# A change to a kernel

A Trainium2 kernel in Tile. Each change is traced through the code before it is run; then its result is given, and at the end why.

## The inputs

From the reference program:

~~~python
D_MODEL = 2048
BATCH = 1
SEQ = 512
DEPTH = 1
DEC_BATCH = 8
DEC_SEQ = 1
PAST_LEN = 2048
PAGE_SIZE = 128
N_META = 16
HEAD_DIM = 64
N_Q_HEADS = 16
N_KV_HEADS = 4
Q_PER_KV = N_Q_HEADS // N_KV_HEADS
ATTN_WIDTH = N_Q_HEADS * HEAD_DIM
KV_WIDTH = N_KV_HEADS * HEAD_DIM
WINDOW = 128
BLOCK = 128
ROPE_THETA = 10000.0
SSM_WIDTH = D_MODEL // 2
SSM_GROUP = 16
N_SSM_GROUPS = SSM_WIDTH // SSM_GROUP
SSM_STATE = 64
EPS = 1e-6
Q_END = ATTN_WIDTH
K_END = Q_END + KV_WIDTH
V_END = K_END + KV_WIDTH
ZA_END = V_END + ATTN_WIDTH
U_END = ZA_END + SSM_WIDTH
ZS_END = U_END + SSM_WIDTH
GA_END = ZS_END + D_MODEL
IN_WIDTH = GA_END + D_MODEL
IN_SPLITS = (Q_END, K_END, V_END, ZA_END, U_END, ZS_END, GA_END)
kernel_name = "hybrid_swa_sink_s5_meta_decode_step"
~~~

The reference program's inputs, by name, type and shape:

~~~text
x_prompt: float32 [1, 512, 2048]
x_sample: float32 [8, 1, 2048]
cache_win_k: float32 [1, 8, 128, 4, 64]
cache_win_v: float32 [1, 8, 128, 4, 64]
cache_meta_k: float32 [1, 8, 16, 4, 64]
cache_meta_v: float32 [1, 8, 16, 4, 64]
state_ssm_re: float32 [1, 8, 64, 64]
state_ssm_im: float32 [1, 8, 64, 64]
meta_tokens: float32 [16, 2048]
norm_gain: float32 [1, 2048]
w_in: float32 [1, 2048, 8704]
q_norm_gain: float32 [1, 64]
k_norm_gain: float32 [1, 64]
sinks: float32 [1, 16]
a_re: float32 [1, 64, 64]
a_im: float32 [1, 64, 64]
log_dt: float32 [1, 64]
b_re: float32 [1, 64, 64, 16]
b_im: float32 [1, 64, 64, 16]
c_re: float32 [1, 64, 16, 64]
c_im: float32 [1, 64, 16, 64]
d_skip: float32 [1, 1024]
w_glu: float32 [1, 1024, 1024]
b_glu: float32 [1, 1024]
w_attn_out: float32 [1, 1024, 2048]
w_ssm_out: float32 [1, 1024, 2048]
w_out: float32 [1, 2048, 2048]
~~~

## The kernel

This version passes the check below. Parts that the changes do not touch are left out, as marked.

~~~python
import math
from contextlib import ExitStack
import numpy as np
import concourse.bass as bass
import concourse.tile as tile
from concourse import mybir
F32 = mybir.dt.float32
F32R = mybir.dt.float32r
I32 = mybir.dt.int32
AF = mybir.ActivationFunctionType
ALU = mybir.AluOpType
AX = mybir.AxisListType
P = 128
L = 66
NB = 2
NC = 132
CH = 268
# ... lines 18 to 69 left out
        self.free, self.spots, self.at = [[f, 0] for f in flats], dict(spots), {}
# ... lines 71 to 76 left out
    def tile(self, shape, dt, name=None):
        n = int(np.prod(shape[1:]))
        if name not in self.at:
            spot = self.spots.get(name)
            if spot:
                base, o = spot
                if base not in self.at:
                    self.at[base] = self.take(self.spots[base, "size"])
                self.at[name] = self.at[base][:, o:]
            else:
                self.at[name] = self.take(n)
        t = self.at[name][:, 0:n]
        return shaped(t if dt == F32 else t.bitcast(dt), shape[1:])
def spots():
    r, o = {("early", "size"): 704, ("prod", "size"): 512, ("late", "size"): 192, ("pow", "size"): 192}, 0
    for nm, n in (("ex_c", 32), ("ex_k", 32), ("ex_r", 32), ("ex_q", 32), ("ex_i", 32), ("sc_n", 64), ("sc_k", 64), ("sc_r", 64),
                  ("sc_s", 64), ("sc_q", 64), ("f_g", 64), ("f_n", 32), ("st32", 32), ("st64", 64), ("m2", 32)):
# ... lines 94 to 96 left out
    for nm, o in (("c96_1", 0), ("c96_2", 192), ("ct1", 0), ("ct2", 256), ("fts", 0)):
        r[nm] = ("prod", o)
    for nm, o in (("Z", 0), ("zc", 64), ("zc2", 128)):
# ... lines 100 to 105 left out
    for nm, sh in KEPT:
# ... lines 107 to 111 left out
def ssm_prep(nc, K, tmp, psum, dram, R, ident, a_prm, later):
# ... lines 113 to 122 left out
    for _ in range(7):
# ... lines 124 to 199 left out
    def powers(tab, z, cnt, tag):
        v.memset(tab[:, 0, :, 0], 1.0)
        v.memset(tab[:, 1, :, 0], 0.0)
        zs = [z]
# ... lines 204 to 224 left out
    zs = yield from powers(T6, z, 6, "za")
# ... lines 226 to 236 left out
    for _ in range(8):
# ... lines 238 to 240 left out
    with later():
# ... lines 242 to 247 left out
    FD = dram.tile([8, 32, P], F32, name="FD")
# ... lines 249 to 269 left out
def ssm_consts(nc, pool, dram, R, D, ub, a_bT, a_bN, a_cT, e32, d_skip, later, free):
# ... lines 271 to 303 left out
    while not free():
# ... lines 305 to 328 left out
    with later():
# ... lines 330 to 338 left out
    kD = dram.tile([P, P], F32, name="kD4", bufs=2)
# ... lines 340 to 376 left out
def ssm_block(nc, pool, R, D, ub, y_out, later):
    v = nc.vector
    U, T = R["U"][ub % 2], R["T"][ub % 2]
    w = pool.tile([P, NB, 4, 2, L], F32, name="w", bufs=1)
    H = R["H"]
# ... lines 382 to 390 left out
    with later():
# ... lines 392 to 443 left out
    with later():
# ... lines 445 to 474 left out
def rsqrt_dve(nc, pool, out, v_, shape, tag, end="t", iters=3):
# ... lines 476 to 478 left out
    v.tensor_scalar(out=oi, in0=vi, scalar1=1, scalar2=None, op0=ALU.arith_shift_right)
    v.tensor_scalar(out=oi, in0=oi, scalar1=-1.0, scalar2=1597463007.0, op0=ALU.mult, op1=ALU.add)
    for _ in range(iters):
        v.tensor_tensor(out=t, in0=v_, in1=out, op=ALU.mult)
        v.scalar_tensor_tensor(out=t, in0=t, scalar=-0.5, in1=out, op0=ALU.mult, op1=ALU.mult)
        v.scalar_tensor_tensor(out=out, in0=t, scalar=1.5, in1=out, op0=ALU.add, op1=ALU.mult)
def sample_heads(nc, pool, dram, smc, idn, raw, rk, rq, ps, later):
    v = nc.vector
    x, sw, rb = (pool.tile([P, 12, 8], F32, name=n, bufs=1) for n in ("x12", "s12", "r12"))
    qs, kvs = (pool.tile([P, n, 8], F32, name=nm, bufs=1) for nm, n in (("qs", 8), ("kvs", 4)))
    for c in range(2):
        cols = slice(4 * c, 4 * c + 4)
        src, swap = (raw[:, k, :, c, 264:268].rearrange("n p j -> p n j") for k in range(2))
        nc.gpsimd.dma_start(out=x[:, :, cols], in_=src)
        for bl in (slice(0, 2), slice(4, 12)):
            nc.gpsimd.dma_start(out=sw[:, bl, cols], in_=swap[:, bl])
        for e in range(2):
            half = slice(64 * e, 64 * e + 64)
            for dst, r, w in ((rb[half, 4:12, cols], rq, 260), (rb[half, 0:2, cols], rk, CH)):
                s = r[e::2, c * w + w - 4:c * w + w]
                nc.gpsimd.dma_start(out=dst, in_=s.unsqueeze(0).to_broadcast([64] + list(s.shape)))
        yield 0.0
    for _ in range(6):
        yield None
    for dst, bl, n in ((qs, slice(4, 12), 0), (kvs[:, 0:2], slice(0, 2), 2)):
        v.tensor_scalar(out=dst, in0=x[:, bl], scalar1=smc[:, n:n + 1], scalar2=smc[:, 4:5], op0=ALU.mult, op1=ALU.mult)
        v.tensor_scalar(out=sw[:, bl], in0=sw[:, bl], scalar1=smc[:, n + 1:n + 2], scalar2=smc[:, 5:6], op0=ALU.mult,
                        op1=ALU.mult)
        v.tensor_tensor(out=dst, in0=dst, in1=sw[:, bl], op=ALU.add)
        v.tensor_tensor(out=dst, in0=dst, in1=rb[:, bl], op=ALU.mult)
    v.tensor_copy(out=kvs[:, 2:4], in_=x[:, 2:4])
    yield 2.0
    yield None
    with later():
        nc.tensor.transpose(out=ps[0:64, 0:128], in_=qs.rearrange("p b s -> p (b s)"), identity=idn)
        nc.tensor.transpose(out=ps[0:32, 128:256], in_=kvs.rearrange("p b s -> p (b s)"), identity=idn)
    yield 0.0
    yield None
    qt = pool.tile([64, P], F32, name="qt", bufs=1)
    kt = pool.tile([32, P], F32, name="kt", bufs=1)
    nc.scalar.copy(out=qt, in_=ps[0:64, 0:128])
    nc.scalar.copy(out=kt, in_=ps[0:32, 128:256])
    qD = dram.tile([8, 8, P], F32, name="qD")
    kD = dram.tile([2, 8, 2, P], F32, name="kD")
    for b in range(8):
        nc.gpsimd.dma_start(out=qD[:, b], in_=qt[8 * b:8 * b + 8])
    for i in range(2):
        for b in range(2):
            nc.gpsimd.dma_start(out=kD[i, :, b], in_=kt[16 * i + 8 * b:16 * i + 8 * b + 8])
# ... lines 528 to 534 stand in the diff
    for r in range(4):
        nc.gpsimd.dma_start(out=vn[r::4], in_=kD[1].rearrange("s b (e d) -> (s b e) d", e=2))
    NK, CK = 144, 9
    s = pool.tile([P, NK], F32, name="ssc", bufs=1)
    new = kD[0].rearrange("s b (e d) -> (s b e) d", e=2)
    def load_k(c):
        t = pool.tile([P, CK, 64], F32, name="cache", bufs=1)
        n = CK if c < 15 else CK - 1
        with later():
            nc.sync.dma_start(out=t[:, 0:n], in_=a_kc[:, c * CK:c * CK + n])
            if n < CK:
                for r in range(4):
                    nc.sync.dma_start(out=t[r::4, n], in_=new)
        return t
    def load_v(c):
        t = pool.tile([P, 4, NK - 1], F32, name="cache", bufs=1)
        with later():
            nc.sync.dma_start(out=t, in_=a_vc[:, 4 * c:4 * c + 4])
        return t
    def weighed(load, by, n, out):
        for c in range(16):
            t = load(c)
            yield 0.0
            for _ in range(CWAIT):
                yield None
            v.tensor_tensor(out=t, in0=t, in1=by, op=ALU.mult)
            v.tensor_reduce(out=out[:, c * n:(c + 1) * n], in_=t, axis=AX.X, op=ALU.add)
            yield 1.5
    yield from weighed(load_k, bc(qv, 1, CK), CK, s)
    m = pool.tile([P, 4], F32, name="m", bufs=1)
    v.tensor_reduce(out=m[:, 0:1], in_=s, axis=AX.X, op=ALU.max)
    v.scalar_tensor_tensor(out=m[:, 0:1], in0=m[:, 0:1], scalar=0.125, in1=sk, op0=ALU.mult, op1=ALU.max)
    v.tensor_scalar(out=m[:, 1:2], in0=m[:, 0:1], scalar1=-1.0, scalar2=None, op0=ALU.mult)
    yield 0.5
    nc.scalar.activation(out=s, in_=s, func=AF.Exp, bias=m[:, 1:2], scale=0.125, accum_out=m[:, 2:3])
    nc.scalar.activation(out=m[:, 3:4], in_=sk, func=AF.Exp, bias=m[:, 1:2])
    yield None
# ... lines 572 to 578 stand in the diff
    oD = dram.tile([P, 64], F32, name="oD")
    nc.gpsimd.dma_start(out=oD, in_=o)
    yield 0.5
    return oD
class Attn:
    def __init__(self, nc, pool, psum, dram, C, oT, gates, raw, rk, rq, later):
        self.nc, self.pool, self.psum, self.dram, self.C, self.oT = nc, pool, psum, dram, C, oT
# ... lines 586 to 595 left out
        self.held, self.later = None, later
    def load(self, i, W, row):
        nc, pool = self.nc, self.pool
        cs = slice(CH - W, CH)
        t = pool.tile([P, 2, 2, W], F32, name="sbw")
        for k in range(2):
            nc.sync.dma_start(out=t[:, k], in_=self.raw[i][k][:, :, cs])
        sb, sw = t[:, 0], t[:, 1]
        rb = pool.tile([P, 2 * W], F32, name="rb")
        for e in range(2):
            nc.sync.dma_start(out=rb[64 * e:64 * e + 64], in_=row(e).unsqueeze(0).to_broadcast([64, 2 * W]))
        return sb, sw, rb
    def load_q(self, kv):
        self.pre = [self.load(4 + n, 260, lambda h: self.rq[2 * n + h]) for n in (2 * kv, 2 * kv + 1)]
    def rope(self, parts, W, g, gs, blocks=False):
        v, C = self.nc.vector, self.C
        sb, sw, rb = parts
        cs = slice(CH - W, CH)
        v.scalar_tensor_tensor(out=sb, in0=sb, scalar=g, in1=C["cos"][:, :, cs], op0=ALU.mult, op1=ALU.mult)
        v.scalar_tensor_tensor(out=sw, in0=sw, scalar=gs, in1=C["sin"][:, :, cs], op0=ALU.mult, op1=ALU.mult)
        yield 1.2
        v.tensor_tensor(out=sb, in0=sb, in1=sw, op=ALU.add)
        rb = rb.rearrange("p (c w) -> p c w", c=2)
        if blocks:
            o = sw.rearrange("p c w -> p (c w)")[:, 0:512]
            for c in range(2):
                x, y = (t[:, c, 0:256].rearrange("p (s b i) -> p b s i", s=2, b=4) for t in (sb, rb))
                v.tensor_tensor(out=o.rearrange("p (b c s i) -> p c b s i", b=4, c=2, s=2)[:, c], in0=x, in1=y, op=ALU.mult)
            sb = o
        else:
            v.tensor_tensor(out=sb, in0=sb, in1=rb, op=ALU.mult)
        yield 1.3
        return sb
    def keys(self, k_out):
        nc, v = self.nc, self.nc.vector
        rows = [self.load(e, CH, lambda h: self.rk[2 * e + h]) for e in range(2)]
        yield None
        for e in range(2):
            sb = yield from self.rope(rows[e], CH, self.C["kg"], self.C["kgs"])
            nc.sync.dma_start(out=k_out[e], in_=sb)
            for h in range(2):
                kv, own = 2 * e + h, slice(64 * h, 64 * h + 64)
# ... lines 638 to 642 left out
                T = [sb[own, c, 8:264].rearrange("p (s b i) -> p b s i", s=2, b=4) for c in range(2)]
                KH, KL = self.KH[kv], self.KL[kv]
# ... lines 645 to 652 left out
    def values(self, e):
        nc, pool = self.nc, self.pool
        sb = pool.tile([P, 2, CH], F32, name="sv")
# ... lines 656 to 665 left out
        with self.later():
            ps, pm = (self.psum.tile([P, 512], F32, name=n) for n in ("tr", "wg"))
            for b in range(4):
                nc.tensor.transpose(out=ps[:, 128 * b:128 * b + 128], in_=vb[:, b], identity=self.C["idn"])
            nc.tensor.transpose(out=pm[0:64, 0:128], in_=mt.rearrange("p r c i -> p (r c i)"), identity=self.C["idn"])
# ... lines 671 to 674 left out
    def queries(self, kv):
        nc, v = self.nc, self.nc.vector
        for j in range(2):
            sb = yield from self.rope(self.pre[j], 260, self.C["qg"], self.C["qgs"], True)
            for h in range(2):
# ... lines 680 to 682 left out
                qv = q.rearrange("p b x -> p (b x)")
                nc.scalar.copy(out=qv[hi], in_=src)
                v.tensor_tensor(out=qv[lo], in0=src, in1=qv[hi].bitcast(F32), op=ALU.subtract)
                self.QT[(kv, 2 * j + h)] = q
                yield 0.7
    def scores(self, kv, b):
        nc, pool, v, C = self.nc, self.pool, self.nc.vector, self.C
        KH = self.KH[kv].rearrange("p b k -> p (b k)")
        KL = self.KL[kv].rearrange("p b k -> p (b k)")
        k0 = 144 * (b - 1) + 16 if b else 0
        S = pool.tile([P, 4, 145], F32, name="S")
        nc.gpsimd.tensor_copy(out=S[:, :, 144], in_=C["sink"][:, 4 * kv:4 * kv + 4])
        for j in range(2):
            ps = self.psum.tile([P, 2, 512], F32, name="aux")
            for e in range(2):
                q = self.QT[(kv, 2 * j + e)][:, b]
# ... lines 699 to 702 left out
            nc.scalar.copy(out=S[:, r, 0:144], in_=ps[:, :, off:off + 144])
            prev = ps[:, :, 0:128] if b else C["neg"].unsqueeze(2).to_broadcast([P, 2, P])
            v.copy_predicated(out=S[:, r, 16:144], mask=bc(C["mprev"], 1, 2), data=prev)
        return S
    def softmax(self, kv, S):
        nc, pool, v, C = self.nc, self.pool, self.nc.vector, self.C
        m = pool.tile([P, 4], F32, name="m")
        v.tensor_reduce(out=m, in_=S, axis=AX.X, op=ALU.max)
        v.tensor_scalar(out=m, in0=m, scalar1=-0.125, scalar2=None, op0=ALU.mult)
        den = pool.tile([P, 4], F32, name="den")
        for r in range(4):
            nc.scalar.activation(out=S[:, r], in_=S[:, r], func=AF.Exp, bias=m[:, r:r + 1], scale=0.125,
# ... lines 715 to 718 left out
        for r in range(4):
            nc.scalar.activation(out=Pn[:, r], in_=S[:, r, 16:144], func=AF.Copy, scale=den[:, r:r + 1])
        v.tensor_tensor(out=Pm, in0=S[:, :, 0:16], in1=bc(den, 2, 16), op=ALU.mult)
        return Pn, Pm
    def turn(self, kv, b, Pn, Pm):
        nc, pool, v, C = self.nc, self.pool, self.nc.vector, self.C
        ps, pv = (self.psum.tile([P, 512], F32, name=n) for n in ("tr", "wg"))
        for r in range(4):
            nc.tensor.transpose(out=ps[:, 128 * r:128 * r + 128], in_=Pn[:, r], identity=C["idn"])
        nc.tensor.transpose(out=pv[0:64, 256:384], in_=Pm.rearrange("p r k -> p (r k)"), identity=C["idn"])
        po = pool.tile([P, 4, P], F32, name="po", bufs=1)
        pt = ps.rearrange("p (r q) -> p r q", r=4)
        v.tensor_tensor(out=po, in0=pt, in1=bc(C["mown"], 1, 4), op=ALU.mult)
        for r in range(4):
            nc.scalar.activation(out=self.pm[0:64, r], in_=pv[0:64, 256:384], func=AF.Copy, scale=C["bd64"][:, r:r + 1])
        parts = [(self.D[kv][b], po), (self.Vm[:, 64 * kv:64 * kv + 64], self.pm)]
        if b:
            pp = pool.tile([P, 4, P], F32, name="pp", bufs=1)
            nc.scalar.copy(out=pp, in_=pt)
            parts.append((self.V[b - 1][:, 64 * kv:64 * kv + 64], pp))
        return pv, parts
    def weigh(self, kv, b, pv, parts):
# ... lines 741 to 745 left out
        for x in range(2):
            o, g = (t[:, :, 0:256].rearrange("p c (s b i) -> p b c s i", s=2, b=4)[:, b]
                    for t in (self.oT[:, 2 * kv + x], self.zr[:, x]))
            nc.vector.tensor_tensor(out=o, in0=pv[:, 128 * x:128 * x + 128].rearrange("p (c s i) -> p c s i", c=2, s=2),
                                    in1=g, op=ALU.mult)
    def gate(self, kv):
        self.zr = self.pool.tile([P, 2, 2, 260], F32, name="zr", bufs=1)
        self.nc.sync.dma_start(out=self.zr.rearrange("p x c w -> p x (c w)"),
                               in_=self.gates[2 * kv:2 * kv + 2].rearrange("x p w -> p x w"))
    def blocks(self, kv, last):
        for b in range(4):
            yield None
            if b == 1 and not last:
                self.load_q(kv + 1)
            with self.later():
                S = self.scores(kv, b)
            yield 0.8
            held, self.held = self.held, (kv, b)
            if held:
                with self.later():
                    parts = self.turn(*held, *self.P)
                yield 0.8
                yield None
                with self.later():
                    self.weigh(*held, *parts)
            if b == 0:
                self.gate(kv)
                ks = slice(64 * kv, 64 * kv + 64)
                dv = self.pool.tile([P, 3, 64], F32, name="dV", bufs=1)
                self.nc.vector.tensor_tensor(out=dv, in0=self.VV[:, 1:4, ks], in1=self.VV[:, 0:3, ks], op=ALU.subtract)
                self.D[kv] = [self.VV[:, 0, ks]] + [dv[:, i] for i in range(3)]
            self.P = self.softmax(kv, S)
            yield 1.2
        if last:
            yield None
            with self.later():
                parts = self.turn(*self.held, *self.P)
            yield 0.8
            yield None
            with self.later():
                self.weigh(*self.held, *parts)
    def sample(self, oD):
        nc, pool, v = self.nc, self.pool, self.nc.vector
        o = pool.tile([P, 2, 64], F32, name="o_s", bufs=1)
        for n in range(2):
            nc.gpsimd.dma_start(out=o[:, n], in_=oD)
        zs = pool.tile([P, 8, 2, 4], F32, name="zs", bufs=1)
        for c in range(2):
            nc.gpsimd.dma_start(out=zs[:, :, c], in_=self.gates[:, :, 260 * c + 256:260 * c + 260].rearrange("b p w -> p b w"))
        yield None
        yield None
        yield None
        ps = self.psum.tile([P, 2, 512], F32, name="aux")
        with self.later():
            nc.tensor.transpose(out=ps[:, 0, 0:128], in_=o.rearrange("p a d -> p (a d)"), identity=self.C["idn"])
        for e in range(2):
            part = slice(64 * e, 64 * e + 64)
            src = ps[part, 0, 0:128].rearrange("p (c j b e) -> p e b c j", c=2, j=4, e=2)[:, e]
            for c in range(2):
                v.scalar_tensor_tensor(out=self.oT[part, :, c, 256:260], in0=src[:, :, c], scalar=4.0, in1=zs[part, :, c],
                                       op0=ALU.mult, op1=ALU.mult)
        yield 0.0
NUNIT = 176
CWAIT = 2
GRAIN = 2
BUDGET = 6.4
GBUDGET = 0.4
BUDGET2, BUDGET3, BUDGET4 = 5.8, 3.2, 4.8
HIGH = 4000
NDELAY = 2
ATTC = (("kg", 1), ("kgs", 1), ("qg", 1), ("qgs", 1), ("mown", P), ("mprev", P), ("bd64", 4), ("sink", 16))
NXR = 10
# ... lines 818 to 824 stand in the diff
class Background:
    def __init__(self, tc, lanes=3):
        self.tc, self.after = tc, ()
        self.lanes = [[] for _ in range(lanes)]
        self.credit, self.fair, self.cap = 0.0, True, 3.0
    def add(self, gen, lane=0):
        self.lanes[lane].append(gen)
    def step(self, budget):
        self.credit = min(self.credit, self.cap) + budget
        ways = list(self.lanes)
        while any(ways) and self.credit > 0:
            for q in ways if self.fair else ways[:1]:
                if not q or self.credit <= 0:
                    continue
                try:
                    with ExitStack() as st:
                        for ins in self.after:
                            st.enter_context(self.tc.issue_after(ins))
# ... lines 843 to 851 left out
    def drain(self):
        while any(self.lanes):
            self.step(1e6)
        self.credit = 0.0
class Stream:
# ... lines 857 to 874 left out
    def fill(self, n):
        while self.made < min(self.limit, self.i + n):
# ... lines 877 to 882 left out
class Quads:
# ... lines 884 to 886 left out
    def __init__(self, tc, nc, w, first, n, pool, more_raw, more_parts):
        self.tc, self.nc, self.w, self.first, self.n, self.pool = tc, nc, w, first, n, pool
        self.more, self.fourth, self.mr, self.mp = None, None, more_raw, more_parts
        self.loaded, self.made, self.i = 0, 0, 0
        self.raw, self.parts = {}, {}
    def load(self, upto):
        while self.loaded < min(upto, 4 * self.n):
            k = self.loaded
            pool, bufs = (self.pool, 3) if k % (3 + self.mr) < 3 else (self.more, self.mr)
            if k == 3 and self.fourth:
                pool, bufs = self.fourth, 1
            if pool is None:
                return
            t = pool.tile([P, 8, P], F32, name="raw", bufs=bufs)
            with self.tc.high_priority(offset=HIGH):
                self.nc.sync.dma_start(out=t, in_=self.w[self.first + k])
            self.raw[k] = t
            self.loaded += 1
    def make(self, r):
        nc = self.nc
        q, s = divmod(r, 7)
        if self.LOADS[s] is not None:
            self.load(4 * q + self.LOADS[s] + 4)
# ... lines 910 to 912 left out
        pool, bufs = (self.pool, 3) if r % (3 + self.mp) < 3 else (self.more, self.mp)
# ... lines 914 to 925 left out
    def upto(self, n):
        while self.made < min(7 * self.n, n):
# ... lines 928 to 933 left out
def trunk(tc, A, O):
    nc = tc.nc
    v = nc.vector
    PS, DR = bass.MemoryType.PSUM, bass.MemoryType.DRAM
    st = ExitStack()
    ent = st.enter_context
    cst = ent(tc.tile_pool(name="cst", bufs=1))
    wp = ent(tc.tile_pool(name="wp", bufs=2))
    ev = ent(tc.tile_pool(name="ev", bufs=2))
    dram = ent(tc.tile_pool(name="dram", bufs=1, space=DR))
    auxc, mmc = (tc.tile_pool(name=n, bufs=b, space=PS) for n, b in (("auxp", 1), ("mmp", 2)))
    aux, mmp = auxc.__enter__(), mmc.__enter__()
    bg = Background(tc)
    bud, grain = [BUDGET], [4]
    ws = Stream(tc, nc, wp, A["w"])
    def const(name, pool=cst, dt=F32, bufs=None):
        t = pool.tile(list(A[name].shape), dt, name="k_" + name, bufs=bufs)
        nc.sync.dma_start(out=t, in_=A[name])
        return t
    R_ = cst.tile([P, 2, CH], F32, name="R")
    at = att = oT = orp = None
    gD = dram.tile([48, P, 520], F32, name="gD")
    yD = dram.tile([8, P, 520], F32, name="yD")
# ... lines 957 to 959 left out
    xn = tc.tile_pool(name="xn", bufs=1)
    xp = xn.__enter__()
# ... lines 962 to 967 left out
    def xk(t, kt, c, w0):
        if (kt % 2, c) == (0, 1):
            return quarter[id(t)][:, kt // 2, w0:CH]
        return t[:, kt // 2, (0, 1 + c)[kt % 2], w0:CH]
    def xkeep(kt, src, c):
        g = gain[:, kt:kt + 1]
        if c is None and kt % 2:
            dst = [(t[:, kt // 2, 1:3] for t in (xh, xl))]
            src = [src]
        else:
            cs = range(2) if c is None else (c,)
            dst = [[xk(t, kt, c, 0) for t in (xh, xl)] for c in cs]
            src = [src[:, c] for c in cs] if len(cs) > 1 else [src]
        dst = [list(d) for d in dst]
# ... lines 982 to 987 left out
    def mm(n, hi_of, lo_of, w0, budget=None, after=None, pool=None, name=None):
        ps = pool.tile([P, 2, 512], F32, name=name) if pool else mmp.tile([P, 2, 512], F32, name="mm")
        W = CH - w0
        for h in range(n):
            wh, wl = ws.get()
            for k in range(8):
                kt = 8 * h + k
                first, last = kt == 0, kt == 8 * n - 1
                for (wt, xo, f, l) in ((wh, hi_of, first, False), (wh, lo_of, False, False), (wl, hi_of, False, last)):
                    for c in range(2):
                        m = nc.tensor.matmul(ps[:, c, 0:W], lhsT=wt[:, k], rhs=xo(kt, c), start=f, stop=l)
                if k % grain[0] == grain[0] - 1:
                    bg.last = m.ins
                    bg.after = (ws.dve,) if at is not None else ()
                    bg.step((bud[0] if budget is None else budget) * grain[0] / 8)
# ... lines 1003 to 1011 left out
    nx = 0
    def xblock(**kw):
        nonlocal nx
        i, nx = XORDER[nx], nx + 1
# ... lines 1016 to 1028 left out
    with tc.tile_pool(name="xld", bufs=2, side="right") as xld:
# ... lines 1030 to 1032 left out
        for _ in range(NWARM):
            nc.tensor.matmul(wt[:, 0:P], lhsT=ones, rhs=ones, start=True, stop=True)
        acc = xld.tile([P, 2, CH], F32, name="acc", bufs=1)
        def square(kt):
            sq = acc if kt == 0 else xld.tile([P, 2, CH], F32, name="xsq")
            nc.scalar.activation(out=sq, in_=xrs[kt], func=AF.Square)
            if kt:
                v.tensor_tensor(out=acc, in0=acc, in1=sq, op=ALU.add)
        def keep(i, ps):
# ... lines 1042 to 1044 left out
            early.append((i, t[:, :, 0:260]))
        xrs, early = [], []
        NB0 = 3
        ps3 = [aux.tile([P, 2, 512], F32, name="aux")] + [mmp.tile([P, 2, 512], F32, name="mm") for _ in range(2)]
        gain = cst.tile([P, 16], F32, name="gain")
        pieces = {0: 1, 1: 1, 2: 2, 4: 4, 8: 4, 12: 4}
        for kt in range(16):
            xr = xld.tile([P, 2, CH], F32, name="xr", bufs=NXR)
            xrs.append(xr)
            nc.sync.dma_start(out=xr, in_=A["x"][:, kt])
            if kt == 0:
                nc.sync.dma_start(out=gain, in_=A["gain"])
            if kt % 8 == 0:
                first = ws.made
                w3 = [ws.tiles(first + j) if kt == 0 else ws.tiles(first + j, xld) for j in range(NB0)]
                ws.made = ws.i = first + NB0
            kp = xkeep(kt, xr, None)
            next(kp)
            for j in range(NB0):
                if kt in pieces:
                    ws.piece(first + j, w3[j], slice(kt % 8, kt % 8 + pieces[kt]))
            next(kp)
            for (_, wh, wl), ps in zip(w3, ps3):
                for (wt, xo, f, l) in ((wh, xh, kt == 0, False), (wh, xl, False, False), (wl, xh, False, kt == 15)):
                    for c in range(2):
                        nc.tensor.matmul(ps[:, c, 0:260], lhsT=wt[:, kt % 8], rhs=xk(xo, kt, c, 8), start=f, stop=l)
            if kt > 1:
                square(kt - 2)
# ... lines 1073 to 1077 left out
        idn = const("idn")
# ... lines 1079 to 1091 left out
        for i, t0, n in toks:
            dg = xld.tile([P, P], F32, name="dg")
            v.tensor_scalar(out=dg[0:n, 0:n], in0=idn[0:n, 0:n], scalar1=rt[0:n, i:i + 1], scalar2=None, op0=ALU.mult)
# ... lines 1095 to 1099 left out
        for i, t in early:
            evac(XORDER[i], t)
        nx = NB0 + 2
    C = {"idn": idn}
    e32, dsk, bglu, smc = const("e32"), const("dsk"), const("bglu"), const("smc")
    sp, Ds = None, {}
    ready, done, uDs = -1, 0, {}
    def ssm_sets():
        nonlocal ready
        for ub in range(8):
            Ds[ub] = {}
            yield from ssm_consts(nc, sp, dram, S, Ds[ub], ub, A["bT"], A["bN"], A["cT"], e32, dsk,
                                  lambda: tc.issue_after(bg.last), lambda: ub - 2 not in Ds)
            ready = ub
    def load_u():
        for ub in sorted(uDs):
            if ub < done + 2:
                ssm_load(nc, S["U"][ub % 2], uDs.pop(ub))
    def ssm(ub):
        nonlocal done
        while ready < ub:
            yield None
        yield from ssm_block(nc, sp, S, Ds[ub], ub, yD[ub], lambda: tc.issue_after(bg.last))
# ... lines 1123 to 1125 left out
    rawD = dram.tile([12, 2, P, 2, CH], F32, name="rawD")
    skD, rkD = (dram.tile([4, 2 * CH], F32, name=n) for n in ("skD", "rkD"))
    sqD, rqD = (dram.tile([16, 520], F32, name=n) for n in ("sqD", "rqD"))
    C["sel"] = const("sel")
    sqs = []
    def heads(i):
        W = CH if i < 4 else 260
# ... lines 1133 to 1136 left out
        nc.sync.dma_start(out=rawD[i][0][:, :, CH - W:], in_=sb)
# ... lines 1138 to 1140 left out
        for q in range(4):
            b = 32 * (q ^ 1)
            nc.sync.dma_start(out=rawD[i][1][b:b + 32, :, CH - W:], in_=sb[32 * q:32 * q + 32])
        sq = ev.tile([P, 2, W], F32, name="t")
        nc.scalar.activation(out=sq, in_=sb, func=AF.Square)
        sqs.append(sq)
        if i % 2:
            if "ax" not in S:
                S["ax"] = aux.tile([P, 2, 512], F32, name="aux")
            ps = S["ax"][:, 1, P:]
            for c in range(2):
                for j in range(2):
                    o = 64 * j + 32 * c
                    nc.tensor.matmul(ps[o:o + 32, 0:W], lhsT=C["sel"], rhs=sqs[j][:, c], start=True, stop=True)
# ... lines 1155 to 1161 left out
    def head_norms():
        for src, dst, p, n in ((skD, rkD, 67, 32), (sqD, rqD, P, 65)):
            r1 = ev.tile([p, n], F32, name="z")
            r2 = ev.tile([p, n], F32, name="z")
            flat2 = lambda t: t.rearrange("a b -> (a b)").rearrange("(p n) -> p n", n=n)
            nc.sync.dma_start(out=r1, in_=flat2(src))
            v.tensor_scalar(out=r1, in0=r1, scalar1=1.0 / 64, scalar2=1e-6, op0=ALU.mult, op1=ALU.add)
            rsqrt_dve(nc, ev, r2, r1, [p, n], "t", "")
            nc.sync.dma_start(out=flat2(dst), in_=r2)
    smp = []
# ... lines 1172 to 1179 stand in the diff
                m = nc.tensor.matmul(bank, lhsT=wt[:, p], rhs=x(p, e), start=first and f and p == 0,
                                     stop=l and p == 7, skip_group_check=not first and len(ps) == 8)
        bg.last = m.ins
    def quad(qs, x, banks, y, done, late=False, step=lambda: None, last=None):
        a, b, c, d = banks
# ... lines 1185 to 1189 left out
        W = [qs.get() for n in range(4)] if late else []
# ... lines 1191 to 1197 left out
        for n, (bank, k) in enumerate(first):
            if late and n < 3:
                continue
            product(bank, qs.get(), x[k], n < 3)
# ... lines 1202 to 1206 left out
        product(c, qs.get(), x[2], False)
# ... lines 1208 to 1211 left out
        if not late:
            product(a, qs.get(), x[1], True)
# ... lines 1214 to 1217 left out
        if last:
            last[0]()
        product(b, qs.get(), x[5], False)
        with tc.high_priority(offset=HIGH):
            if last:
                last[1](b)
# ... lines 1224 to 1227 left out
    tauc = tc.tile_pool(name="tau", bufs=1, side="right")
    tau = tauc.__enter__()
    tbc = tc.tile_pool(name="tb", bufs=1, side="right")
    tb = tbc.__enter__()
    tt = [tau.tile([P, 2, 4, 260], F32R, name=f"tau{p}") for p in range(8)]
    def taus():
        xgs = []
        def load(p):
            if p < 8:
                xgs.append(tb.tile([P, 2, 2, CH], F32, name="xg", bufs=4))
                with tc.issue_after(bg.last):
                    nc.sync.dma_start(out=xgs[p], in_=A["x"][:, 2 * p:2 * p + 2])
        for p in range(3):
            load(p)
        yield 0.0
        for p in range(8):
            load(p + 3)
# ... lines 1245 to 1247 left out
            T = tb.tile([P, 4, 260], F32, name="T", bufs=2)
# ... lines 1249 to 1256 left out
    bg.add(taus())
    qs = Quads(tc, nc, A["w"], ws.i + 2 * NA, NQ, wp, 3, 2)
    ws.limit = qs.first
    for i in range(NA):
        if i == NA - 1:
            bg.drain()
            tbc.__exit__(None, None, None)
            qrc = tc.tile_pool(name="qr", bufs=1, side="right")
            qs.more = qrc.__enter__()
            qs.load(3)
            xblock(after=lambda h: qs.upto(1 + h))
        else:
            xblock()
    mmc.__exit__(None, None, None)
    prc = tc.tile_pool(name="prf", bufs=1, space=PS)
    prp = prc.__enter__()
# ... lines 1273 to 1275 left out
    S = {}
    flats = [xp.tile([P, 8 * CH], F32, name="work", tag=n) for n in ("xhq", "xlq")]
    bg.add(ssm_prep(nc, kept(flats[0][:, 0:NKEPT]), Places([flats[1], flats[0][:, NKEPT:]], spots()), aux, dram, S, C["idn"],
                    A["prm"], lambda: tc.issue_after(bg.last)))
    kD = dram.tile([P, NKEPT], F32, name="kept")
    def again():
        nc.gpsimd.dma_start(out=kD, in_=flats[0][:, 0:NKEPT])
        quarters()
        raw = [qs.more.tile([P, 8, P], F32, name="raw", bufs=3).rearrange("p k n -> p (k n)") for _ in range(3)]
        raw = [raw[n // 3][:, CH * (n % 3):CH * (n % 3) + CH] for n in range(8)]
        for n, r in enumerate(raw):
            nc.sync.dma_start(out=r, in_=A["x"][:, 2 * n, 1])
        yield 0.0
        yield None
        for n, r in enumerate(raw):
            list(xkeep(2 * n, r, 1))
            yield 0.5
    for q in range(NQ):
        if q == NQ - 1:
            bg.drain()
# ... lines 1296 to 1299 left out
        i0, nx, nst = nx, nx + 2, 0
        def step():
            nonlocal nst
            nst += 1
            if (q, nst) == (NQ - 1, 3):
                bg.add(again())
            bg.step(GBUDGET if q < NQ - 1 else 1.2)
            if q == NQ - 1:
                if nst == 1:
                    ws.i = ws.made = qs.first + 4 * NQ
                    ws.limit = NUNIT
                if nst > 4:
                    ws.fill(nst - 4)
        quad(qs, xs, [banks[k] for k in "abcd"], y, lambda n: evac(XORDER[i0 + n], y[n], y[n]), step=step)
    prc.__exit__(None, None, None)
    mmc = tc.tile_pool(name="mmp", bufs=2, space=PS)
    mmp = mmc.__enter__()
# ... lines 1317 to 1322 stand in the diff
    nc.sync.dma_start(out=kt_, in_=kD)
    S.update(kept(kt_))
    for n_, (kind, n) in enumerate(ORDER1):
        kw = {} if n_ else dict(pool=aux, name="aux")
        if kind == "x":
            xblock(**kw)
            continue
        if kind == "h":
            heads(n)
            if n == 11:
                head_norms()
                bg.add(samples(), lane=2)
            continue
        if sp is None:
            spool = tc.tile_pool(name="ssm", bufs=2, side="right")
            sp = spool.__enter__()
            S["T"] = [sp.tile([P, 4, P], F32, name="T") for _ in range(2)]
            S["U"] = [sp.tile([P, 4, 16 + NC], F32, name="U") for _ in range(2)]
            for T, U in zip(S["T"], S["U"]):
# ... lines 1342 to 1344 left out
            S["H"] = sp.tile([P, 4, 2, 9 + NC], F32, name="H", bufs=1)
            S["d0"] = [sp.tile([P, 8, L], F32, name="d0") for _ in range(2)]
            for t in (S["H"][:, :, :, 8], *(d[:, :, 0] for d in S["d0"])):
                nc.gpsimd.memset(t, 0.0)
            S["ax"] = S.get("ax") or aux.tile([P, 2, 512], F32, name="aux")
            S["bu"] = [aux.tile([P, 512], F32, name=n) for n in ("tr", "wg")] + [S["ax"][:, 0]]
            S["kp"] = S["ax"][:, 1, 0:P]
            bg.add(ssm_states(nc, sc, sp, S, A["h0"]), lane=1)
            bg.add(ssm_sets(), lane=1)
            grain[0] = GRAIN
        ps = mm_x(0, **kw)
        uf = sp.tile([P, 2, CH], F32, name="uf", bufs=1)
        with tc.high_priority(offset=HIGH):
            v.tensor_tensor(out=uf, in0=ps, in1=R_, op=ALU.mult)
        uD = dram.tile([P, 2 * CH], F32, name="uD", bufs=8)
        nc.gpsimd.dma_start(out=uD, in_=flat(uf))
        uDs[n] = uD
        load_u()
# ... lines 1363 to 1369 stand in the diff
        spool.__exit__(None, None, None)
        scst.__exit__(None, None, None)
        orp = ent(tc.tile_pool(name="orp", bufs=1, side="right"))
        oT = orp.tile([P, 8, 2, 260], F32, name="oT")
        att = tc.tile_pool(name="att", bufs=2, side="right")
        ap = att.__enter__()
        attc = const("attc", ap, bufs=1)
        C["cos"], C["sin"] = (attc[:, CH * 2 * n:CH * 2 * n + 2 * CH].rearrange("p (c w) -> p c w", c=2) for n in range(2))
        o = 4 * CH
        for nm, n in ATTC:
            C[nm] = attc[:, o:o + n]
            o += n
        C["mprev"] = C["mprev"].bitcast(I32)
        C["bd64"] = C["bd64"][0:64]
        nc.scalar.activation(out=C["sink"], in_=C["sink"], func=AF.Copy, scale=8.0)
        C["neg"] = ap.tile([P, 1], F32, name="neg", bufs=1)
        nc.gpsimd.memset(C["neg"], NEG)
        at = Attn(nc, ap, aux, dram, C, oT, gD[24:32], rawD, rkD, rqD, lambda: tc.issue_after(bg.last))
        vals = [at.values(e) for e in range(2)]
        keys = at.keys(O["k"])
        for g in (*vals, keys):
            next(g)
        yield None
        for g in vals:
            yield from g
        yield from keys
        at.load_q(0)
        grain[0] = 4
        yield None
        for kv in range(4):
            yield from at.queries(kv)
            if kv == 0:
# ... lines 1402 to 1407 stand in the diff
    bud[0] = BUDGET2
    bg.add(attention())
    def part(ts):
        return lambda k, c: ts[k][:, 260 * c:260 * c + 260]
    def pieces(t, n):
# ... lines 1413 to 1418 left out
    def attended():
        nonlocal late
        for i, (cache, out) in enumerate((("wk", "s_win_k"), ("wv", "s_win_v"))):
            nc.gpsimd.dma_start(out=O[out][:, 0:127], in_=A[cache])
            nc.gpsimd.dma_start(out=O[out][:, 127], in_=smp[1][i].rearrange("s b d -> s (b d)"))
        att.__exit__(None, None, None)
        late = tc.tile_pool(name="late", bufs=1, side="right")
        a2 = late.__enter__().tile([P, 16, 520], F32R, name="A2")
# ... lines 1427 to 1432 left out
    while nx < 47:
# ... lines 1434 to 1436 left out
    for kt in range(16):
        for c in range(2):
            nc.tensor.matmul(ps[:, c, 0:260], lhsT=w2[kt // 8][0][:, kt % 8], rhs=xk(xl, kt, c, 8), start=kt == 0, stop=False)
# ... lines 1440 to 1444 left out
    for kt in range(16):
        for j in range(2):
            for c in range(2):
                nc.tensor.matmul(ps[:, c, 0:260], lhsT=w2[kt // 8][j][:, kt % 8], rhs=xk(xh, kt, c, 8), start=False,
                                 stop=(kt, j) == (15, 1))
    with tc.high_priority(offset=HIGH):
        evac(XORDER[47], ps[:, :, 0:260])
# ... lines 1452 to 1467 left out
    sD = dram.tile([16, P, 520], F32, name="sD")
    for i in range(16):
        gs = ev.tile([P, 2, 260], F32, name="t")
        nc.sync.dma_start(out=flat(gs), in_=gD[i])
        ps = mm(1, part(Y2), part(Y2[8:]), 8)
        with tc.high_priority(offset=HIGH):
            z = ev.tile([P, 2, 260], F32, name="z")
# ... lines 1475 to 1480 stand in the diff
    cb = []
    qs = Quads(tc, nc, A["w"], NUNIT, 8, wp, 4, 2)
    qs.fourth = ent(tc.tile_pool(name="fourth", bufs=1))
    for i in range(16):
        p = i // 2
# ... lines 1486 to 1491 left out
        if i > 12:
            qs.load(i - 11)
        if i == 15:
            qs.upto(1)
        ps = mm(1, part(Ah), part(Al), 8)
        with tc.high_priority(offset=HIGH):
# ... lines 1498 to 1502 left out
            cb.append(c)
# ... lines 1504 to 1511 left out
    late.__exit__(None, None, None)
    qs.more = ent(tc.tile_pool(name="rwp", bufs=1, side="right"))
    mmc.__exit__(None, None, None)
    prc = tc.tile_pool(name="prp", bufs=1, space=PS)
    prp = prc.__enter__()
    for j in range(0, 16, 2):
        xr, y = [], []
        for n in range(2):
            xr.append(ev.tile([P, 2, 260], F32, name="t"))
            nc.sync.dma_start(out=xr[n], in_=A["x"][:, j + n, :, 8:CH])
            y.append(ev.tile([P, 2, 260], F32, name="z"))
# ... lines 1523 to 1534 left out
        quad(qs, [lambda p, e, n=n: cb[p][:, e, n] for n in range(7)], [banks[k] for k in "abcd"], y, done, late=j == 0,
             last=(ready, finish))
    for t in (prc, auxc):
        t.__exit__(None, None, None)
# ... lines 1539 to 1546 left out
def _constants():
# ... lines 1548 to 1562 left out
    h["idn"] = np.eye(P, dtype=np.float32)
    return h
def _layout(i):
# ... lines 1566 to 1578 left out
    za, u, zs = (units(w, a, a + 1024) for a in (1536, 2560, 3584))
# ... lines 1580 to 1585 left out
    xw = xw.reshape(2048, 48, P)[:, XORDER]
    x = list(np.concatenate([gs, zs, za, ga]).reshape(48, 2, P, 1024)[XORDER])
    n0 = 5 + NA
    parts = [np.stack([x.pop(0) for _ in range(3)], 1).reshape(6, P, 1024)] + [x.pop(0) for _ in range(n0 - 3)]
    parts.append(quads(xw[:, n0:n0 + 2 * NQ].reshape(2048, 256 * NQ)))
    del x[:2 * NQ]
    heads = np.concatenate([k, va, q])
    for kind, n in ORDER1:
        parts.append(x.pop(0) if kind == "x" else (u if kind == "u" else heads)[2 * n:2 * n + 2])
# ... lines 1595 to 1599 left out
    for nm in "qk":
        gq = i[nm + "_norm_gain"][0]
        sw = np.concatenate([gq[32:], gq[:32]])
        h[nm + "g"] = cc(np.concatenate([gq, gq])[:, None])
        h[nm + "gs"] = cc(np.concatenate([sw, sw])[:, None])
    h["smc"] = cc(np.concatenate([h[nm] for nm in ("qg", "qgs", "kg", "kgs")] + [h[nm][:, 0, 264:265] for nm in ("cos", "sin")], 1))
    h["sink"] = np.broadcast_to(i["sinks"][0][None], (P, 16))
    h["bd64"] = np.concatenate([h["bd64"]] * 2)
    h["attc"] = cc(np.concatenate([h.pop(nm).reshape(P, 2 * CH) for nm in ("cos", "sin")] + [h.pop(nm) for nm, _ in ATTC], 1))
    h["ssk"] = cc(np.tile(i["sinks"][0], 8)[:, None])
    for nm in "kv":
        a = np.concatenate([i[f"cache_meta_{nm}"][0], i[f"cache_win_{nm}"][0][:, 1:]], 1)
        a = np.repeat(a.transpose(0, 2, 1, 3), 4, axis=1).reshape(P, 143, 64)
        h[nm + "c"] = cc(a if nm == "k" else a.transpose(0, 2, 1))
        h["w" + nm] = cc(i[f"cache_win_{nm}"][0][:, 1:].reshape(8, 127, 256))
# ... lines 1615 to 1635 left out
def _results(r):
# ... lines 1637 to 1641 left out
    kv = []
    for nm in "kv":
        a = np.zeros((536, 256), np.float32)
        a[cols] = r[nm].reshape(256, 2 * CH).T
        kv.append(a.reshape(536, 4, 64))
    win = [a[400:528][None, None] for a in kv]
    meta = [a[0:16][None, None] for a in kv]
# ... lines 1649 to 1651 left out
    sw = [r[k].reshape(1, 8, 128, 4, 64) for k in ("s_win_k", "s_win_v")]
    out = (y[16:528][None], y[528:][:, None], win[0], win[1], meta[0], meta[1], ps[0], ps[1], sw[0], sw[1], ss[0], ss[1])
    return tuple(np.ascontiguousarray(a) for a in out)
def kernel(**inputs):
    import concourse.bacc as bacc
    from concourse.bass_utils import run_bass_kernel_spmd
    arrays = _layout(inputs)
    nc = bacc.Bacc("TRN2", target_bir_lowering=False, num_devices=1)
    A, O = {}, {}
    for k, a in arrays.items():
        A[k] = nc.dram_tensor("in_" + k, a.shape, mybir.dt.from_np(a.dtype), kind="ExternalInput").ap()
    for k, s in _OUTS.items():
        O[k] = nc.dram_tensor("out_" + k, s, F32, kind="ExternalOutput").ap()
    with tile.TileContext(nc, schedule_with_timeline_sim=True) as tc:
        trunk(tc, A, O)
    r = run_bass_kernel_spmd(nc, [{"in_" + k: a for k, a in arrays.items()}], core_ids=[0])
    return _results({k: r.results[0]["out_" + k] for k in _OUTS})
~~~

## The check

Each version is built for the chip and then run in the instruction-level simulator with its race detector on. The run must end, and the outputs must be finite and agree with the reference within bounds. A version can fail by a data race, a semaphore race, a deadlock, NaN or inf, wrong values, a read of memory that it has not written, or a refusal by the build. The simulator fills memory that was never written with NaN and refuses most reads of bytes that still belong to an earlier tile. Tile gives a tile its slot at its first write; tiles of one tag take their slots in the order in which the code first writes them, while other ready work may be reordered; a deadlock over slots is found when the kernel is built.

## Change 1, to the kernel above

~~~diff
--- before.py
+++ after.py
@@ -528,7 +528,7 @@
     return qD, kD
 def sample_weigh(nc, pool, dram, qD, kD, a_sink, a_kc, a_vc, later):
     v = nc.vector
-    qv, vn = (pool.tile([P, 64], F32, name=n, tag=t, bufs=1) for n, t in (("qv", "x12"), ("vn", "s12")))
+    qv, vn = (pool.tile([P, 64], F32, name=n, bufs=1) for n in ("qv", "vn"))
     sk = pool.tile([P, 1], F32, name="sk", bufs=1)
     nc.gpsimd.dma_start(out=qv, in_=qD.rearrange("s b (e d) -> (s b e) d", e=2))
     nc.gpsimd.dma_start(out=sk, in_=a_sink)
@@ -572,7 +572,7 @@
     v.tensor_tensor(out=m[:, 2:3], in0=m[:, 2:3], in1=m[:, 3:4], op=ALU.add)
     v.reciprocal(out=m[:, 2:3], in_=m[:, 2:3])
     v.tensor_scalar(out=s, in0=s, scalar1=m[:, 2:3], scalar2=None, op0=ALU.mult)
-    o = pool.tile([P, 64], F32, name="o_s", tag="r12", bufs=1)
+    o = pool.tile([P, 64], F32, name="o_s", tag="qv", bufs=1)
     yield 0.5
     yield from weighed(load_v, bc(s[:, 0:NK - 1], 1, 4), 4, o)
     v.scalar_tensor_tensor(out=o, in0=vn, scalar=s[:, NK - 1:NK], in1=o, op0=ALU.mult, op1=ALU.add)
@@ -818,7 +818,7 @@
 NWARM = 9
 NA, NQ = 4, 14
 XORDER = list(range(16, 25)) + list(range(16)) + list(range(32, 48)) + list(range(25, 32))
-ORDER1 = [(k, 0) for k in "xuhhhuhhhuhhhuhhhuuuu"]
+ORDER1 = [(k, 0) for k in "xuhuhuhuhuhuhuhuhhhhh"]
 for _k in "hu":
     for _n, _i in enumerate([i for i, o in enumerate(ORDER1) if o[0] == _k]):
         ORDER1[_i] = (_k, _n)
@@ -1172,8 +1172,8 @@
     def samples():
         qk = yield from sample_heads(nc, sp, dram, smc, C["idn"], rawD, rkD, rqD, S["ax"][:, 1, P:],
                                      lambda: tc.issue_after(bg.last))
-        smp.extend([*qk, (yield from sample_weigh(nc, sp, dram, *qk, A["ssk"], A["kc"], A["vc"],
-                                                   lambda: tc.issue_after(bg.last)))])
+        smp.extend(qk)
+        smp.append((yield from sample_weigh(nc, smpl, dram, *qk, A["ssk"], A["kc"], A["vc"], lambda: tc.issue_after(bg.last))))
     def product(bank, W, x, first, ps=range(8)):
         for p in ps:
             for (wt, e, f, l) in ((W[0], 0, True, False), (W[0], 1, False, False), (W[1], 0, False, True)):
@@ -1317,6 +1317,8 @@
     qrc.__exit__(None, None, None)
     tauc.__exit__(None, None, None)
     bg.drain()
+    smplc = tc.tile_pool(name="smpl", bufs=1)
+    smpl = smplc.__enter__()
     scst = tc.tile_pool(name="scst", bufs=1, side="right")
     sc = scst.__enter__()
     kt_ = sc.tile([P, NKEPT], F32, name="kept")
@@ -1363,7 +1365,7 @@
         bg.add(ssm(n))
     def attention():
         nonlocal at, att, oT, orp
-        while len(smp) < 3:
+        while not smp:
             yield None
         nc.sync.dma_start(out=O["pst"], in_=S["pst"])
         nc.sync.dma_start(out=O["sst"], in_=S["sst"])
@@ -1402,6 +1404,8 @@
                 for _ in range(NDELAY):
                     yield None
             yield from at.blocks(kv, kv == 3)
+        while len(smp) < 3:
+            yield None
         yield from at.sample(smp[2])
         yield from attended()
     bg.fair, bg.cap = False, 2.0
@@ -1475,6 +1479,7 @@
             v.scalar_tensor_tensor(out=z, in0=gs, scalar=1.0, in1=ps, op0=ALU.add, op1=ALU.mult)
             nc.sync.dma_start(out=sD[i], in_=flat(z))
     bg.drain()
+    smplc.__exit__(None, None, None)
     xn.__exit__(None, None, None)
     Ah, Al = parts["a"]
     cbp = ent(tc.tile_pool(name="cbp", bufs=1))
~~~

### Trace

1. Inventory.
- Hunk 528: `qv` and `vn` drop the shared tags `x12`/`s12` and get slots named `qv` and `vn`, bufs=1.
- Hunk 572: `o` moves from tag `r12` to tag `qv`.
- Hunk 818: `ORDER1` changes its order. It is read by `trunk` and `_layout`.
- Hunk 1172: `sample_heads` stays in `sp`; `sample_weigh` goes to `smpl`. `smp` is filled in two steps.
- Hunk 1317: `smpl`, an SBUF pool on the default side, opens after `bg.drain()` and before `scst`.
- Hunk 1363: `attention` starts once `smp` is not empty.
- Hunk 1402: the wait for three entries moves to just before `at.sample(smp[2])`.
- Hunk 1475: `smplc` exits after `bg.drain()` and before `xn`.

2. `ORDER1` counts. The new string is x, then u at 1,3,5,7,9,11,13,15 (8 of them), and h at 2,4,...,16 (8) and 17 to 20 (4). That is 1+8+12 = 21 letters; the old string has 1 x, 8 u, 12 h. The numbering loop gives h 0..11 and u 0..7. `_layout` appends `[2*n:2*n+2]` per entry by the same list, so the weight stream and the consumption order agree, and `NUNIT` does not move.

3. First user of each shared object under the new order. Index 0 is x, through `aux`. Index 1 is u, so `sp` and `S["ax"]` exist before the first head at index 2, as before. `heads(i)` writes `S["ax"][:, 1, P:]` only for odd i, with both `sqs` entries alive. Can a u between an even and an odd head evict a square? The squares are `ev` tag `t`, bufs 2. The printed u branch writes `uf` in `sp` and `uD` in DRAM, and no `ev` tile. The old order also had a u between h8 and h9. Whether `sqs` is cleared stands in lines left out, and does not depend on the order.

4. The u's now arrive faster: u7 is at index 15. Does a DRAM or SBUF buffer overflow? `uD` has `bufs=8` for eight tiles. `load_u` loads ub only while `ub < done + 2`: with done=0, it loads 0 and 1; u2 waits in `uDs`. A middle trip, done=3, permits 4, into `U[0]`, last used by 2, which is finished. The last, 7, needs done=6. The update of `done` is in lines left out. `uf` is a single slot, read by its own DMA before the next write, which Tile orders.

5. Bank sharing. `S["kp"]` is columns 0:128 of the same bank where heads and `sample_heads` use columns 128 and up. Could a `start=True` there clear an accumulation in `kp`? The Trainium skill's PSUM page says a first matmul clears bits of the whole bank in the written quadrants. The `kp` matmuls are in lines left out. The old order also had `ssm_sets` in lane 1 beside odd heads and beside the sample transposes, so no new kind of neighbour appears, but the interleaving differs. Heads' matmuls are each complete with `start=True, stop=True`, and the sample's two uses are transposes, so they carry no partial sum. A `kp` group would be hurt only if it were left open across a yield, which the printed lines do not show.

6. Start of `attention`. It is in lane 0 behind ssm(0..7). `ssm(7)` needs `ready` = 7, so `ssm_consts` for every ub is traced, and `ssm_states` precedes it in lane 1. Then `while not smp`. `samples` was added at h11, the last entry of `ORDER1`, before `bg.add(attention())`. `smp.extend(qk)` runs only after `sample_heads` returned, so the last `sp` accesses, the DMAs from `qt` and `kt`, are traced before `spool.__exit__`. Does the still running `sample_weigh` touch `sp`? Its `pool` argument is `smpl`: `qv`, `vn`, `sk`, `ssc`, `cache`, `m`, `qv` again. None is in `sp`. It uses no PSUM, so `S["ax"]`, `tr` and `wg` are also finished when Attn asks for `aux`, `tr` and `wg`. `smpl` is bound in `trunk` before the generator first runs.

7. Reuse of tag `qv`. The first tile is written by the DMA from `qD` and read in all 16 trips of `weighed(load_k, bc(qv, 1, CK), ...)`. `o` is first written by the reduce of trip c=0 of `load_v`, then c=1..15 fill columns 4c..4c+3, 64 in all. The last `qv` read is in K trip 15, traced before. So the slot frees before `o` needs it, with no circle. `vn` has its own slot, written by four DMAs `vn[r::4]` that cover all 128 partitions, and is read once at the end. `o` then goes to `oD` by DMA. Size: both are [P,64] fp32. `cache` takes 576 and then 572 floats under one tag, as before.

8. Names and tags. The old code used `tag="x12"` to share with a tile made with `name="x12"`, so a given name is the tag. `tag="qv"` therefore meets `name="qv"`. `m` in `smpl` and `m` in the attention pool belong to different pools.

9. The late wait. After four kv's, lane 0 yields None until `smp` has 3. With `fair` False lane 0 goes first; when it gives None, another lane must get a turn. The handler of None is left out, but the passing version also waited on lane 2 from lane 0 (`while len(smp) < 3`), with `fair` False. Can `drain` spin? The sample generator depends on nothing of lane 0 and has finitely many yields (32 trips), so lane 0 ends. `attended` reads `smp[1]`, which is `kD`, and `at.sample` gets `smp[2]`, which is `oD`: `extend(qk)` puts two, `append` the third.

10. DVE order with `bg.after = (ws.dve,)`. The sample's vector work now gets an order edge behind the already traced weight operation. That operation depends on earlier weight loads and slots, never on sample results: no printed line makes a trunk matmul of this phase read `smpl`. The cache DMA on sync waits for the previous trip's reduce, which precedes it in the trace, so no cycle forms.

11. Pool nesting on the default side. `xn` is below `smpl`; `xld`, `tau`, `tb`, `qr`, `scst`, `ssm`, `orp`, `att` and `late` are on the right. `smplc.__exit__` comes after the drain, so `sample_weigh` is complete, and before `xn.__exit__`: last opened, first closed. `cbp` and `fourth` open after. A pool in lines left out would already have had to close before `xn`.

12. Space. `smpl` holds 256+256+4+576+2304+16 bytes, about 3.4 KiB with padding. `sp` loses `cache`, `ssc`, `sk` and `m`, about 2.9 KB, so the SSM phase grows by about 0.5 KB. In the attention and late phases the 3.4 KiB is new; the totals of `wp`, `ev`, `xn` and `att` cannot be formed from the printed lines. A refusal for space remains possible.

13. DRAM dependencies. `rkD` and `rqD` are written by `head_norms` at h11, before `samples` is added and before `attention` reads them. `rawD` is complete for all 12 heads. The readers follow the writers in the trace and Tile orders them.

14. Weighing. No fault is certain. The riskiest new access is `sample_weigh` running while `sp`'s bytes belong to `orp` and `att`; it is closed by `sample_weigh(nc, smpl, dram, ...)`, since every tile of it comes from `smpl`. What remains is the unsummed space, then the unseen `kp` lines. The forecast is a pass.

Verdict before the run: it passes the check (chance of passing: 79 in 100).

### Result

The version produced NaN or inf.

~~~text
NonfiniteError: gD_73 has 66560 nan elements, 50%
~~~

## Trying a fix

A `gD` block holds 128·520 = 66560 elements, so the message describes a read of two blocks, one unwritten. That fits `gate(0)`, which loads `gates[0:2]`, that is `gD[24:26]`. `XORDER` puts 24 at position 8 but 25 to 31 at positions 41 to 47. `ORDER1` holds one x, so `attention` is added with `nx` at 38, and blocks 45, 46 and 47 still come first. Formerly the wait for three `smp` entries held attention back through 32 cache trips; `while not smp` drops that accidental delay, so the load is traced before the write. A repair must order every gate load after its blocks. Waiting alone cannot serve, since block 31 ends at position 47, where `nx` no longer counts. So 25 to 31 go before 44 to 47, and each `at.blocks` waits.

~~~diff
--- before.py
+++ after.py
@@ -818,5 +818,5 @@
 NWARM = 9
 NA, NQ = 4, 14
-XORDER = list(range(16, 25)) + list(range(16)) + list(range(32, 48)) + list(range(25, 32))
+XORDER = list(range(16, 25)) + list(range(16)) + list(range(32, 44)) + list(range(25, 32)) + list(range(44, 48))
 ORDER1 = [(k, 0) for k in "xuhuhuhuhuhuhuhuhhhhh"]
 for _k in "hu":
@@ -1404,4 +1404,6 @@
                 for _ in range(NDELAY):
                     yield None
+            while nx < 39 + 2 * kv:
+                yield None
             yield from at.blocks(kv, kv == 3)
         while len(smp) < 3:
~~~

Block 25+2kv now stands at position 37+2kv; `nx` of 39+2kv means the next block has begun, so its evacuation is likely traced. The largest wait, 45, is met inside `while nx < 47`, so the drain cannot spin on it. `at.sample` follows and finds all gates. Positions 0 to 36, the quads included, are unchanged, and `_layout` follows `XORDER`. Risk remains in left-out lines that might assume which block is last, or in another early read. Chance of passing: 83 in 100.

The patched version passed the check.

The run confirms the reordered `XORDER` and the wait together; neither ran alone, and the patched version was not run on a chip. The fault is cured. "Waiting alone cannot serve" is too strong: a flag set after `evac(XORDER[47], ...)` could serve. That a block's evacuation is traced before the next block begins was a guess at left-out lines. Waiting before `at.blocks` also holds back work that needs no gate; just before `self.gate(kv)` would suffice.

## Why change 1 failed

Tile orders a load behind a write only if the write was traced first; a later write merely waits for the load. Nothing printed in the failing version ties `gate` to `nx`: before change 1 the order had rested on how long the sample's cache trips, and the last u of the old `ORDER1`, kept attention from starting. By the code a chip would be harmed too: the DMA would fetch stale DRAM as gates (not run).

The trace in hindsight. Step 6 followed the earlier start of `attention` but tested only pools, PSUM and `sp`. Step 13 closed DRAM order with `rkD`, `rqD` and `rawD`, and wrote "The readers follow the writers in the trace". That holds for these three but not for `gD`, which no step visited, although `gate` is printed and `Attn` receives `gD[24:32]`. Step 4 saw that the u's arrive faster but asked only about buffers: attention queues behind `ssm(7)`, which the new `ORDER1` adds five heads before its end and the old one added last, so this too can let attention begin earlier. Setting `XORDER` against the count of `nx` at `bg.add(attention())` would have shown the gap. Step 9 asked whether the late wait ends and what `smp` then holds, not what the early wait had protected. Step 14 named the wrong riskiest access. The space risk of step 12 was not met by this run. The counts in steps 2, 4 and 7 hold.

To carry over. When a wait at the head of a background generator is moved or weakened, or the work that it queues behind is reordered, list everything the generator reads that other code writes, in DRAM or on chip, and count, in trace order, whether each writer comes first.
